# A change to a kernel

A Trainium2 kernel in Tile. Each change is traced through the code before it is run; then its result is given, and at the end why.

## The reference

~~~python
import jax, jax.numpy as jnp
from jax import lax
import numpy as np
D_MODEL = 2048
BATCH = 1
SEQ = 512
DEPTH = 1
D_A = D_MODEL // 2
HEAD_SIZE = 64
N_HEADS_A = D_A // HEAD_SIZE
LORA_W = 64
LORA_A = 64
D_B = D_MODEL // 2
CONV_GROUPS = 16
CONV_WIDTH = 3
N_BRANCH = 2
RMS_EPS = 1e-6
GN_EPS = 64e-5
COLS_A = 3 * D_A + LORA_W + LORA_A
OFF_ZA = COLS_A
OFF_B = OFF_ZA + D_A
OFF_GATE = OFF_B + 4 * D_B
N_IN = OFF_GATE + N_BRANCH * D_MODEL
kernel_name = "hybrid_rwkv7_shortconv_gated_merge"
def rms_norm(x, g):
    xf = x.astype(jnp.float32)
    y = xf * lax.rsqrt(jnp.mean(xf * xf, axis=-1, keepdims=True) + RMS_EPS)
    return (y * g.astype(jnp.float32)).astype(x.dtype)
def shift_time(u, n):
    return jnp.pad(u, ((0, 0), (n, 0), (0, 0)))[:, : u.shape[1]]
def wkv7_scan(r, decay, k, v, kk, b):
    def step(S, inp):
        r_t, w_t, k_t, v_t, kk_t, b_t = inp
        sa = jnp.einsum('bhvk,bhk->bhv', S, -kk_t)
        S = (S * w_t[:, :, None, :]
             + sa[..., None] * b_t[:, :, None, :]
             + v_t[..., None] * k_t[:, :, None, :])
        y_t = jnp.einsum('bhvk,bhk->bhv', S, r_t)
        return S, y_t
    xs = (jnp.swapaxes(r, 0, 1), jnp.swapaxes(decay, 0, 1), jnp.swapaxes(k, 0, 1),
          jnp.swapaxes(v, 0, 1), jnp.swapaxes(kk, 0, 1), jnp.swapaxes(b, 0, 1))
    bsz, _, nh, n = r.shape
    S0 = jnp.zeros((bsz, nh, n, n), jnp.float32)
    _, y = lax.scan(step, S0, xs)
    return jnp.swapaxes(y, 0, 1)
def rwkv7_mix(pa, w0, w2, a0, a2, k_k, k_a, r_k, lnx_g, lnx_b):
    bsz, t, _ = pa.shape
    pa = pa.astype(jnp.float32)
    r = pa[..., :D_A]
    k = pa[..., D_A:2 * D_A]
    v = pa[..., 2 * D_A:3 * D_A]
    xw = pa[..., 3 * D_A:3 * D_A + LORA_W]
    xa = pa[..., 3 * D_A + LORA_W:]
    f = lambda p: p.astype(jnp.float32)
    w_log = -jax.nn.softplus(-(f(w0) + jnp.tanh(xw) @ f(w2))) - 0.5
    decay = jnp.exp(-jnp.exp(w_log))
    a = jax.nn.sigmoid(f(a0) + xa @ f(a2))
    hs = (bsz, t, N_HEADS_A, HEAD_SIZE)
    kk = (k * f(k_k)).reshape(hs)
    kk = kk / jnp.maximum(jnp.sqrt(jnp.sum(kk * kk, axis=-1, keepdims=True)), 1e-12)
    k = k * (1.0 + (a - 1.0) * f(k_a))
    r_h, k_h, v_h = r.reshape(hs), k.reshape(hs), v.reshape(hs)
    b_h = kk * a.reshape(hs)
    y = wkv7_scan(r_h, decay.reshape(hs), k_h, v_h, kk, b_h)
    mu = jnp.mean(y, axis=-1, keepdims=True)
    var = jnp.mean(jnp.square(y - mu), axis=-1, keepdims=True)
    y = ((y - mu) * lax.rsqrt(var + GN_EPS)).reshape(bsz, t, D_A) * f(lnx_g) + f(lnx_b)
    bonus = jnp.sum(r_h * k_h * f(r_k), axis=-1, keepdims=True) * v_h
    return y + bonus.reshape(bsz, t, D_A)
def short_conv_mix(pb, conv_w):
    bg = pb[..., :D_B]
    cg = pb[..., D_B:2 * D_B]
    hb = pb[..., 2 * D_B:]
    u = cg * hb
    y = conv_w[0] * shift_time(u, 2) + conv_w[1] * shift_time(u, 1) + conv_w[2] * u
    return bg * y
def setup_inputs(seed: int = 0) -> dict:
    key = jax.random.key(seed)
    ks = jax.random.split(key, 24)
    L, D = DEPTH, D_MODEL
    nrm = lambda k, s, sc: jax.random.normal(k, s, jnp.float32) * sc
    return {
        "x": nrm(ks[0], (BATCH, SEQ, D), 1.0),
        "c": nrm(ks[1], (BATCH, D), 1.0),
        "ada_w": nrm(ks[2], (L, D, 3 * D), 0.5 * D ** -0.5),
        "ada_b": nrm(ks[3], (L, 3 * D), 0.01),
        "pre_gain": 1.0 + nrm(ks[4], (L, D), 0.05),
        "post_gain": 1.0 + nrm(ks[5], (L, D), 0.05),
        "w_in": nrm(ks[6], (L, D, N_IN), D ** -0.5),
        "mu_shift": jax.random.uniform(ks[7], (L, COLS_A), jnp.float32),
        "w0": nrm(ks[8], (L, D_A), 1.0),
        "w2": nrm(ks[9], (L, LORA_W, D_A), 0.5 * LORA_W ** -0.5),
        "a0": nrm(ks[10], (L, D_A), 0.5),
        "a2": nrm(ks[11], (L, LORA_A, D_A), 0.5 * LORA_A ** -0.5),
        "k_k": 0.85 + nrm(ks[12], (L, D_A), 0.05),
        "k_a": 1.0 + nrm(ks[13], (L, D_A), 0.05),
        "r_k": nrm(ks[14], (L, N_HEADS_A, HEAD_SIZE), 0.1),
        "lnx_gain": 1.0 + nrm(ks[15], (L, D_A), 0.05),
        "lnx_bias": nrm(ks[16], (L, D_A), 0.01),
        "conv_w": nrm(ks[17], (L, CONV_WIDTH, D_B), CONV_WIDTH ** -0.5),
        "p_a": nrm(ks[18], (L, D_A, D), D_A ** -0.5),
        "p_b": nrm(ks[19], (L, D_B, D), D_B ** -0.5),
        "w_out": nrm(ks[20], (L, D, D), D ** -0.5),
    }
def reference(x, c, ada_w, ada_b, pre_gain, post_gain, w_in, mu_shift, w0, w2, a0, a2,
              k_k, k_a, r_k, lnx_gain, lnx_bias, conv_w, p_a, p_b, w_out):
    D = D_MODEL
    c_act = jax.nn.silu(c)
    for l in range(DEPTH):
        mod = c_act @ ada_w[l] + ada_b[l]
        shift = mod[:, None, :D]
        scale = mod[:, None, D:2 * D]
        gate = mod[:, None, 2 * D:]
        h = rms_norm(x, pre_gain[l]) * (1.0 + scale) + shift
        proj = h @ w_in[l]
        pa = proj[..., :COLS_A]
        pa = pa + (shift_time(pa, 1) - pa) * mu_shift[l]
        z_a = proj[..., OFF_ZA:OFF_B]
        pb = proj[..., OFF_B:OFF_B + 3 * D_B]
        z_b = proj[..., OFF_B + 3 * D_B:OFF_GATE]
        g_a = proj[..., OFF_GATE:OFF_GATE + D]
        g_b = proj[..., OFF_GATE + D:]
        y_a = rwkv7_mix(pa, w0[l], w2[l], a0[l], a2[l], k_k[l], k_a[l], r_k[l],
                        lnx_gain[l], lnx_bias[l]).astype(x.dtype)
        y_a = (y_a * jax.nn.silu(z_a)) @ p_a[l]
        y_b = (short_conv_mix(pb, conv_w[l]) * jax.nn.silu(z_b)) @ p_b[l]
        m = jax.nn.sigmoid(g_a) * y_a + jax.nn.sigmoid(g_b) * y_b
        o = m @ w_out[l]
        x = x + gate * rms_norm(o, post_gain[l])
    return x
_drawn_inputs = setup_inputs
def setup_inputs(seed=0):
    import zlib
    import numpy as np
    out = dict(_drawn_inputs(seed))
    spreads = {}
    factors = {'ada_b': 4.421,
     'post_gain': 3.69,
     'w2': 3.985,
     'k_k': 36.959,
     'k_a': 4.656,
     'lnx_gain': 6.495,
     'lnx_bias': 51.062}
    for name, (base, spread) in spreads.items():
        noise = np.random.default_rng([zlib.crc32(name.encode()), seed]).standard_normal(out[name].shape)
        drawn = base * np.exp(spread * noise) if base else spread * noise
        out[name] = __import__('jax').numpy.asarray(drawn.astype(out[name].dtype))
    for name, factor in factors.items():
        out[name] = (out[name] * factor).astype(out[name].dtype)
    return out
~~~

## The kernel

This version passes the check below. Parts that the changes do not touch are left out, as marked.

~~~python
import math
from contextlib import ExitStack
import concourse.bass as bass
import concourse.tile as tile
from concourse import mybir
from concourse._compat import with_exitstack
F32 = mybir.dt.float32
F32R = mybir.dt.float32r
I32 = mybir.dt.int32
AF = mybir.ActivationFunctionType
ALU = mybir.AluOpType
PSUM = bass.MemoryType.PSUM
DRAM = bass.MemoryType.DRAM
P = 128
T = 512
D = 2048
KT = D // P
DA = 1024
NP = DA // P
NH = 2
HS = 64
C = 64
NC = T // C
HB = C // 2
RMS_EPS = 1e-6
GN_EPS = 64e-5
NQ = D // T
NG4 = 4
DECAY = math.exp(-0.5)
MAGIC = 0x5F3759DF
HOP, SURE, SOON, SUM = 0.2, 0.8, 0.5, 0.35
PACE = 106.0
T_R, T_K, T_V, T_LORA, T_ZA, T_BG, T_CG, T_HB, T_ZB, T_GA, T_GB = 0, 8, 16, 24, 25, 33, 41, 49, 57, 65, 81
NT_IN = 97
PRM = {}
# ... lines 36 to 40 left out
NPRM = _n
NY = 3
NYC = 10
NM = 42
NGB, NGA = 16, 14
BANKS = dict(mm=2, pg=2, pc=2, py=1, sm=1)
NR = 4
NTMP = 7
RAW = 4
GROUPS = ((0, 1, 0, 4), (0, 2, 4, 16), (1, 1, 0, 4), (2, 2, 0, 16), (4, 2, 0, 12), (6, 2, 0, 12), (4, 4, 12, 16),
          (8, 4, 0, 12), (12, 4, 0, 12))
NX = 3
NFULL = 2
KREST = 8
NXY = 0
FIRST = (T_R, T_K, T_V, T_LORA) + tuple(t + i for i in range(NX) for t in (T_CG, T_HB, T_BG, T_ZB))
NADA = 6
NOPEN = 3
NSEQ = 2
COST = dict(c=2.36, m=1.1, h=1.0, hi=0.68, lo=1.35, dve=0.72, pool=1.35, rate=380e3, lag=2.2, begin=25.0, late=3.6,
            ahead=0.7)
ALL = {getattr(mybir.EngineType, e) for e in ("PE", "DVE", "Activation", "Pool", "SP")}
@with_exitstack
def trunk(ctx: ExitStack, tc: tile.TileContext, xT_d, x_d, prm_d, crow_d, ada1_d, ada2_d, rows_d, w_d, lora_d, pa_d, pb_d,
          wo_d, out_d):
    nc = tc.nc
    V, A, G, TE, S = nc.vector, nc.scalar, nc.gpsimd, nc.tensor, nc.sync
    cst = ctx.enter_context(tc.tile_pool(name="cst", bufs=1))
    hp = ctx.enter_context(tc.tile_pool(name="hp", bufs=1))
    wp = ctx.enter_context(tc.tile_pool(name="wp", bufs=1))
    ev = ctx.enter_context(tc.tile_pool(name="ev", bufs=1))
    yp = ctx.enter_context(tc.tile_pool(name="yp", bufs=NY))
    dp = ctx.enter_context(tc.tile_pool(name="dp", bufs=2, space=DRAM))
    psp = {"mm": ctx.enter_context(tc.tile_pool(name="psp", bufs=1, space=PSUM))}
    psp["pg"] = psp["mm"]
    def bank(tag, name, n=T):
        return psp[tag].tile([P, T], F32, tag=tag, bufs=BANKS[tag], name=name)[:, 0:n]
    def yslot(name, dt=F32, pool=yp):
        return pool.tile([P, T], dt, tag="ys", name=name)
    prm = cst.tile([P, NPRM], F32, name="prm")
    A.dma_start(prm, prm_d)
    def pc(name, i, n=1):
        o = PRM[name] + i
        return prm[:, o:o + n]
    ident = cst.tile([P, P], F32, name="ident")
    G.memset(ident, 1.0)
    G.affine_select(ident, ident, [[-1, P]], ALU.is_equal, 0.0, base=0, channel_multiplier=1)
    ones = cst.tile([P, C], F32, name="ones")
    G.memset(ones, 1.0)
    hsum = ev.tile([P, T], F32, tag="cv", bufs=1, name="hsum")[:, 0:P]
# ... lines 91 to 93 left out
    hsumr = cst.tile([P, P], F32R, name="hsumr")
    V.tensor_copy(hsumr, hsum)
    gmask = cst.tile([P, P], F32, name="gmask")
# ... lines 97 to 101 left out
    omu = cst.tile([P, 25], F32, name="omu")
    V.tensor_scalar(omu, pc("mu", 0, 25), -1.0, 1.0, ALU.mult, ALU.add)
    hw0 = cst.tile([P, 16], F32, name="hw0")
    V.tensor_scalar(hw0, pc("w0", 0, 16), 0.5, None, ALU.mult)
    oka = cst.tile([P, 8], F32, name="oka")
    V.tensor_scalar(oka, pc("ka", 0, 8), -1.0, 1.0, ALU.mult, ALU.add)
    def hslot(name, dt=F32R):
        return hp.tile([P, T], dt, tag="h", bufs=2 * KT, name=name)
    hH, hL = [None] * KT, [None] * KT
    def rsqrt(y, s, u, it=3):
        V.tensor_scalar(y.bitcast(I32), s.bitcast(I32), 1, None, ALU.logical_shift_right)
        V.tensor_scalar(y.bitcast(I32), y.bitcast(I32), -1, MAGIC, ALU.mult, ALU.add)
        for _ in range(it):
            V.tensor_tensor(u, y, y, ALU.mult)
            V.scalar_tensor_tensor(u, u, -0.5, s, ALU.mult, ALU.mult)
            V.scalar_tensor_tensor(y, u, 1.5, y, ALU.add, ALU.mult)
    def split(H, L, src, eng=G):
        A.activation(H, src, AF.Copy)
        eng.tensor_tensor(L, src, H.bitcast(F32), ALU.subtract)
    def quarter(src, name):
        raw = wp.tile([P, 4, P], F32, tag="raw", bufs=RAW, name=f"raw_{name}")
        S.dma_start(raw, src)
        H = wp.tile([P, 4, P], F32R, tag="wH", bufs=4, name=f"wH_{name}")
        L = wp.tile([P, 4, P], F32R, tag="wL", bufs=4, name=f"wL_{name}")
        split(H, L, raw)
        return H, L
    def three(ps, wH, wL, xH, xL, start, stop):
        TE.matmul(ps, wH, xH, start=start, stop=False)
        TE.matmul(ps, wH, xL, start=False, stop=False)
        TE.matmul(ps, wL, xH, start=False, stop=stop)
    def product(ps, src, rH, rL, name):
        n = len(rH)
        for q in range(n // 4):
            H, L = quarter(src(q), f"{name}_{q}")
            for i in range(4):
                k = 4 * q + i
                three(ps, H[:, i, :], L[:, i, :], rH[k], rL[k], k == 0, k == n - 1)
    cs = cst.tile([P, KT], F32, name="cs")
# ... lines 140 to 142 left out
    first = {}
    mixers = ExitStack()
    gp = mixers.enter_context(tc.tile_pool(name="gp", bufs=4))
    for i in range(1 + NX):
        g4 = gp.tile([P, 4, T], F32, tag="Gm", name=f"firsts{i}")
        first.update({t: g4[:, k, :] for k, t in enumerate(FIRST[4 * i:4 * i + 4])})
    yb_s = dp.tile([NP, P, T], F32, tag="yb", bufs=1, name="yb_s")
    with tc.tile_pool(name="ap", bufs=1) as ap, tc.tile_pool(name="psa", bufs=1, space=PSUM) as psa:
# ... lines 151 to 153 left out
        crow = ap.tile([P, D], F32, tag="ada", bufs=NADA, name="crow")[0:1, :]
        A.dma_start(crow, crow_d)
        ada, accs = {}, {}
        def fetch(j, parts=(0, 1)):
            for i in parts:
                ada[j, i] = ap.tile([P, D], F32, tag="ada", bufs=NADA, name=f"ada{j}_{i}")
                S.dma_start(ada[j, i], ada1_d[j, i])
# ... lines 161 to 167 left out
        def load():
            k0, n, ts = blocks[len(raws)]
            raw = wp.tile([P, 4, P], F32, tag="raw", bufs=RAW, name=f"fraw{k0}_{ts[0]}")
            ts = sorted(ts)
            step = ts[1] - ts[0] if n < 4 else 1
            S.dma_start(raw.rearrange("p (i k) c -> p i k c", k=n),
                        w_d[ts[0]:ts[-1] + 1:step, k0 // 4, :, k0 % 4:k0 % 4 + n, :].rearrange("i p k c -> p i k c"))
            raws.append((raw, {t: n * i for i, t in enumerate(ts)}))
        def halve():
            k0, n, ts = blocks[len(loaded)]
            raw, at = raws[len(loaded)]
            H = wp.tile([P, 4, P], F32R, tag="wH", bufs=4, name=f"fH{k0}_{ts[0]}")
            L = wp.tile([P, 4, P], F32R, tag="wL", bufs=4, name=f"fL{k0}_{ts[0]}")
            split(H, L, raw)
            loaded.append((H, L, at))
# ... lines 183 to 185 left out
        orow = ap.tile([P, P], F32, name="orow")[0:1, :]
        G.memset(orow, 1.0)
        ab1 = ap.tile([P, KT], F32, name="ab1")
        V.tensor_scalar(ab1, pc("ab", KT, KT), 1.0, None, ALU.add)
        V.tensor_tensor(ab1, ab1, pc("pre", 0, KT), ALU.mult)
        cth = ap.tile([P, D], F32, tag="ada", bufs=NADA, name="cth")[0:1, :]
        A.activation(cth, crow, AF.Tanh, scale=0.5)
        V.scalar_tensor_tensor(crow, cth, 1.0, crow, ALU.add, ALU.mult)
        csr = psa.tile([P, D], F32, name="csr")
        def columns(j, i):
            if i == 0:
                accs[j] = ap.tile([P, 2], F32, tag="acc", bufs=3, name=f"acc{j}")
            V.scalar_tensor_tensor(ada[j, i], ada[j, i], 0.5, csr, ALU.mult, ALU.mult, accum_out=accs[j][:, i:i + 1])
        xs, md = {}, {}
        def scales(j):
            md[j] = ap.tile([P, 2], F32, tag="md", bufs=3, name=f"md{j}")
            A.activation(md[j][:, 1:2], accs[j][:, 1:2], AF.Identity, bias=ab1[:, j:j + 1], scale=pc("pre", j))
            A.activation(md[j][:, 0:1], accs[j][:, 0:1], AF.Identity, bias=pc("ab", j))
        def modulate(j, rstd):
            xs[j] = ap.tile([P, T], F32, tag="t", bufs=3, name=f"xs{j}")
            V.scalar_tensor_tensor(xs[j], xT[j], md[j][:, 1:2], rstd, ALU.mult, ALU.mult)
            hH[j], hL[j] = hslot(f"hH{j}"), hslot(f"hL{j}")
            A.activation(hH[j], xs[j], AF.Identity, bias=md[j][:, 0:1])
        def lower(j):
            V.scalar_tensor_tensor(hL[j], xs.pop(j), md[j][:, 0:1], hH[j].bitcast(F32), ALU.add, ALU.subtract)
        pss = bank("mm", "pss")
        for k in range(KT):
            sq = ap.tile([P, T], F32, tag="t", bufs=3, name=f"sq{k}")
# ... lines 214 to 219 left out
        sums = ap.tile([P, T], F32, tag="t", bufs=3, name="sums")
# ... lines 221 to 225 left out
        ms = ap.tile([P, 3, 4], F32, name="ms")
        V.tensor_scalar(ms[:, 0], pst, 1.0 / (32 * D), RMS_EPS, ALU.mult, ALU.add)
        rsqrt(ms[:, 1], ms[:, 0], ms[:, 2])
        rsb = ap.tile([P, 4, P], F32, tag="t", bufs=3, name="rsb")
# ... lines 230 to 238 left out
        rstd = ap.tile([P, T], F32, name="rstd")
# ... lines 240 to 247 left out
        now = COST["begin"]
# ... lines 249 to 255 left out
        done, opened, units, at = 0, [], [], {}
        for b, (k0, n, ts) in enumerate(blocks):
            units += [(b, t, k0, n) for t in ts]
        left = {b: len(ts) for b, (_, _, ts) in enumerate(blocks)}
        def land(size):
            clk["dma"] = max(clk["dma"], now + COST["lag"]) + size / COST["rate"]
            return clk["dma"]
        def begins(e):
            w, j = e
            return max(clk["dve"], lands[j] if w[0] == "c" else at[e])
# ... lines 266 to 297 left out
        def evict(t, k0, ps):
# ... lines 299 to 306 left out
            else:
                c = ap.tile([P, T], F32, tag="s", bufs=3, name=f"fs{k0}_{t}")
# ... lines 309 to 313 left out
        while units or opened:
# ... lines 315 to 332 left out
            if u[5] == n:
                opened.remove(u)
                evict(t, k0, ps)
                left[b] -= 1
                while done < len(blocks) and left[done] == 0:
                    done += 1
        order.__exit__(None, None, None)
    psp["pc"] = psp["py"] = psp["sm"] = ctx.enter_context(tc.tile_pool(name="psq", bufs=1, space=PSUM))
    early = [("b", j, T_GB + j) for j in range(NGB)] + [("a", j, T_GA + j) for j in range(KT - NGA, KT)]
    gate_s = {e[:2]: k for k, e in enumerate(early)}
    th_s = dp.tile([len(early), P, T], F32, tag="th", bufs=1, name="th_s")
    ya_s = dp.tile([NP, P, T], F32, tag="ya", bufs=1, name="ya_s")
    za = {}
    with tc.tile_pool(name="rp", bufs=1) as rp, tc.manual_schedule(engines=ALL):
        now = 0.0
        busy = dict(DVE=0.0, ACT=0.0, POOL=0.0, DMA=0.0, port=0.0)
        sides = []
        def spend(t):
            nonlocal now
            now += t
        def run(eng, cost, f, *args, **kw):
            two = eng in ("POOL", "DVE2")
            e = eng[:3] if eng == "DVE2" else eng
            while busy[e] > now + SOON:
                yield busy[e] - SOON
            f(*args, **kw)
            busy[e] = max(now, busy[e], busy["port"] if two else 0.0) + cost
            if two:
                busy["port"] = busy[e]
            return busy[e] + HOP
        def fetch(size, out, src, fixed=1.9):
            S.dma_start(out, src)
            begin = max(now, busy["DMA"])
            busy["DMA"] = begin + size / 300.0
            return busy["DMA"] + fixed
        books = {tag: [[0.0] for _ in range(n)] for tag, n in BANKS.items()}
        def take(tag, name, n=T):
            while books[tag][0][0] is None or books[tag][0][0] > now:
                yield now + 0.25 if books[tag][0][0] is None else books[tag][0][0]
            books[tag].pop(0)
            book = [None]
            books[tag].append(book)
            return bank(tag, name, n), book
        def four(ps):
            return ps.rearrange("p (a b) -> p a b", a=4)
        def tmp(name, dt=F32):
            return rp.tile([P, T], dt, tag="t", bufs=NTMP, name=name)
        def c3(t):
            return t.rearrange("p (c t) -> p c t", c=NC)
        def two_products(ps, w, H, L):
            TE.matmul(ps, w, H, start=True, stop=False)
            TE.matmul(ps, w, L, start=False, stop=True)
            spend(0.46)
        def slow_rsqrt(eng, cost, y, v, u):
            yield from run("DVE", cost, V.tensor_scalar, y.bitcast(I32), v.bitcast(I32), 1, None, ALU.logical_shift_right)
            yield from run("DVE", cost, V.tensor_scalar, y.bitcast(I32), y.bitcast(I32), -1, MAGIC, ALU.mult, ALU.add)
            for _ in range(3):
                yield from run(eng, cost, V.tensor_tensor, u, y, y, ALU.mult)
                yield from run(eng, cost, V.scalar_tensor_tensor, u, u, -0.5, v, ALU.mult, ALU.mult)
                t = yield from run(eng, cost, V.scalar_tensor_tensor, y, u, 1.5, y, ALU.add, ALU.mult)
            return t
        halves = (slice(0, HS), slice(HS, P))
        hold, rkv, ops = {}, [dict() for _ in range(NP)], [dict() for _ in range(NP)]
        def lerp(dst, ps, i):
            m = ev.tile([P, T], F32, tag="th", bufs=1, name=f"lm{i}")
            t = yield from run("ACT", 0.68, A.activation, m, ps, AF.Copy, scale=pc("mu", i))
            yield t
            yield from run("DVE", 0.72, V.scalar_tensor_tensor, dst[:, 1:T], ps[:, 1:T], omu[:, i:i + 1], m[:, 0:T - 1],
                           ALU.mult, ALU.add)
            t = yield from run("DVE", 0.2, V.tensor_scalar, dst[:, 0:1], ps[:, 0:1], omu[:, i:i + 1], None, ALU.mult)
            return t
        def use_rkv(j, t, ps, book):
            if t // NP == 2:
                pad = rp.tile([P, T + 2 * C], F32, tag="v", bufs=2, name=f"v{t}")
                d = pad[:, C:C + T]
                yield from run("POOL", 0.16, G.memset, pad[:, 0:C], 0.0)
                yield from run("POOL", 0.16, G.memset, pad[:, C + T:], 0.0)
                rkv[j]["vpad"] = pad
            else:
                d = rp.tile([P, T], F32, tag="rk", bufs=2, name=f"rk{t}")
            book[0] = yield from lerp(d, ps, t)
            yield book[0]
            rkv[j]["rkv"[t // NP]] = d
        def evac_z(ps, book, name):
            th = ev.tile([P, T], F32, tag="th", bufs=1, name=f"th_{name}")
            yield (yield from run("ACT", 0.62, A.activation, th, ps, AF.Tanh, scale=0.5))
            o = yslot(name)
            book[0] = yield from run("DVE", 0.69, V.scalar_tensor_tensor, o, th, 1.0, ps, ALU.add, ALU.mult)
            return o
        def use_cg(i, ps, book):
            cg = ev.tile([P, T], F32, tag="cv", bufs=1, name=f"cg{i}")
            book[0] = yield from run("ACT", 0.62, A.activation, cg, ps, AF.Copy)
            hold["cg", i] = cg
        def use_hb(i, ps, book):
            u = ev.tile([P, T], F32, tag="u", bufs=1, name=f"u{i}")
            book[0] = yield from run("DVE", 0.69, V.tensor_tensor, u, ps, hold.pop(("cg", i)), ALU.mult)
            yield book[0]
            v = ev.tile([P, T], F32, tag="cv", bufs=1, name=f"cv{i}")
            yield (yield from run("ACT", 0.73, A.activation, v, u, AF.Copy, scale=pc("cw", 16 + i)))
            yield from run("DVE2", 0.72, V.scalar_tensor_tensor, v[:, 1:T], u[:, 0:T - 1], pc("cw", 8 + i), v[:, 1:T],
                           ALU.mult, ALU.add)
            yield from run("DVE2", 1.0, V.scalar_tensor_tensor, v[:, 2:T], u[:, 0:T - 2], pc("cw", i), v[:, 2:T],
                           ALU.mult, ALU.add)
            hold["cv", i] = v
        def use_bg(i, ps, book):
            book[0] = yield from run("DVE", 0.69, V.tensor_tensor, hold["cv", i], ps, hold["cv", i], ALU.mult)
        def use_zb(i, ps, book):
            yb = yield from evac_z(ps, book, f"yb{i}")
            t = yield from run("DVE2", 0.7, V.scalar_tensor_tensor, yb, hold.pop(("cv", i)), 0.5, yb, ALU.mult, ALU.mult)
            yield t
            fetch(256, yb_s[i], yb)
        def use_conv(i, t, f, ps, book):
            if i < NX:
                book[0] = yield from run("DVE", 0.69, V.tensor_tensor, first[t], ps, first[t], ALU.add)
                yield book[0]
                ps, book = first[t], [None]
            yield from f(i, ps, book)
            if i < NX and f is use_zb:
                at["extra"] += 1
        def use_za(j, ps, book):
            za[j] = yield from evac_z(ps, book, f"za{j}")
        def use_gate(k, ps, book):
            th = yslot(f"th{k}")
            book[0] = yield from run("ACT", 0.62, A.activation, th, ps, AF.Tanh, scale=0.5)
            yield book[0]
            fetch(256, th_s[k], th)
        USES = ((T_CG, use_cg), (T_HB, use_hb), (T_BG, use_bg), (T_ZB, use_zb))
        due = []
        def uses():
            while True:
                while not due:
                    yield now + 0.3
                due[0][0] = max(due[0][0], now)
                yield due[0][0]
                yield from due.pop(0)[1]
        keep = rp.tile([P, NC // 4, C], F32, name="keep")
        laH = [rp.tile([P, T], F32R, name=f"laH{i}") for i in range(2)]
        laL = rp.tile([P, T], F32R, name="laL")
        wz = rp.tile([P, 2, P], F32R, name="wz")
        BKs = [rp.tile([P, NC, 2, P], F32, name="BK0"), None]
        GG = rp.tile([P, 2, NC, P], F32, name="GG0")
        XB = rp.tile([P, NC, P], F32, name="XB")
        SB = rp.tile([P, 2, P], F32, name="SB")
        UB = rp.tile([P, P], F32, name="UB")
        rooms = {}
        def zeros():
            yield from run("POOL", 0.2, G.memset, keep, 1.0)
            yield from run("POOL", 0.2, G.memset, keep[:, :, 0:1], 0.0)
            for z, t in ((BKs[0], 1.9), (XB, 1.0), (SB, 0.3), (UB, 0.2)):
                yield from run("POOL", t, G.memset, z, 0.0)
            at["zeros"] = 1
        def room_of(name, zero=False):
            if name not in rooms:
                rooms[name] = gp.tile([P, 2, NC, P], F32, tag="Gm", name=name)
                if zero:
                    yield (yield from run("POOL", 1.0, G.memset, rooms[name][:, 0], 0.0))
            return rooms[name][:, 0], rooms[name][:, 1]
# ... lines 490 to 501 left out
                yield from run("POOL", 1.3, G.tensor_tensor, laL[b, :], la[b, :], laH[i][b, :].bitcast(F32), ALU.subtract)
# ... lines 503 to 508 left out
        def lowrank(ps, w, i):
            TE.matmul(ps, w, laH[i], start=True, stop=False)
            TE.matmul(ps, wz[:, i], laL, start=False, stop=True)
            spend(0.46)
        def prepare(j, got, out):
            n = f"_{j}"
            wa = rp.tile([P, 2, P], F32R, tag="wa", name="wa" + n)
# ... lines 516 to 523 left out
                t = yield from run("POOL", 0.46, G.tensor_tensor, wa[o, i], raw[o, 0, i], raw[o, 1, i], ALU.subtract)
# ... lines 525 to 533 left out
            yield from run("DVE", 0.55, V.tensor_scalar, lw, lw, -0.5 * DECAY, -0.5 * DECAY, ALU.mult, ALU.add)
# ... lines 535 to 540 left out
            dec = rp.tile([P, NC, C + 1], F32, tag="dec", name="dec" + n)
# ... lines 542 to 545 left out
            end = rp.tile([P, NC], F32, tag="end", bufs=3, name="end" + n)
            yield from run("ACT", 0.22, A.activation, end.unsqueeze(2), dec[:, :, C:C + 1], AF.Copy)
            yield from run("DVE", 0.55, V.tensor_scalar, a, a, 0.5, 0.5, ALU.mult, ALU.add)
# ... lines 549 to 555 left out
            yield SURE + (yield from run("POOL", 1.3, G.tensor_tensor, sL, sq, sH.bitcast(F32), ALU.subtract))
# ... lines 557 to 559 left out
            book[0] = yield from run("DVE", 0.69, V.tensor_scalar, sq, psk, 1e-24, None, ALU.max)
            kk = tmp("kk" + n)
            u = tmp("u" + n)
            yield from run("POOL", 0.82, G.tensor_scalar, u, a, pc("ka", j), oka[:, j:j + 1], ALU.mult, ALU.add)
# ... lines 564 to 569 left out
            if j == 1:
                BKs[1] = gp.tile([P, NC, 2, P], F32, tag="Gm", name="BK1")
                yield (yield from run("POOL", 1.9, G.memset, BKs[1], 0.0))
            AR = rp.tile([P, NC, P], F32, tag="AR", bufs=2, name="AR" + n)
            BK = BKs[j % 2]
# ... lines 575 to 588 left out
            yield SURE + (yield from run("POOL", 1.3, G.tensor_tensor, bL, kr, bH.bitcast(F32), ALU.subtract))
# ... lines 590 to 594 left out
            bon = rp.tile([P, T], F32, tag="bon", bufs=2, name="bon" + n)
            book[0] = yield from run("DVE", 0.69, V.tensor_tensor, bon, psb, vv, ALU.mult)
            out.update(bon=bon)
        def invert(j, AR, out, made, **_):
            n = f"_{j}"
            yield made + SURE
            GB, GK = (yield from room_of("GG")) if j % 2 else (GG[:, 0], GG[:, 1])
            BK = BKs[j % 2]
# ... lines 603 to 609 left out
                    book[0] = yield from run("DVE", 0.7, V.tensor_tensor, g[:, c0:c0 + 4, :], four(pg),
                                             gmask.unsqueeze(1).to_broadcast([P, 4, P]), ALU.mult)
# ... lines 612 to 616 left out
            NB = NH * NC * 2
            s1 = dp.tile([NH * NC, 2, HB, HB], F32, tag="s1", name="s1" + n)
# ... lines 619 to 622 left out
            M = rp.tile([P, NC * P], F32, tag="M", name="M" + n)
            wide = lambda r: M[r:r + NB].rearrange("p (a b) -> p a b", a=HB)
            part = lambda i, h: M[blk[h][1], i * NC * HB:(i + 1) * NC * HB].rearrange("p (c t) -> p c t", c=NC)
            X, XT = wide(0), wide(C)
            TT = M.rearrange("p (a b) -> p a b", a=HB)
            Xg = rp.tile([P, HB, HB // NG4], F32, tag="Xg", name="Xg" + n)
# ... lines 629 to 636 left out
            for s in range(HB - 1):
                m, u = HB - 1 - s, s // NG4 + 1
                w = rp.tile([P, 76], F32, tag="invt", name=f"invt{n}_{s}")[:, 0:m * u].rearrange(
# ... lines 640 to 648 left out
            s2 = dp.tile([NH * NC, 2, HB, HB], F32, tag="s2", name="s2" + n)
            s3 = dp.tile([NH * NC, 2, HB, HB], F32, tag="s3", name="s3" + n)
# ... lines 651 to 687 left out
        def chunks(j, AR, GB, GK, bon, end, vpad, solved, **_):
# ... lines 689 to 693 left out
            BK = BKs[j % 2]
# ... lines 695 to 766 left out
            st = rp.tile([P, 4, NC], F32, tag="st", name="st" + n)
# ... lines 768 to 770 left out
            yield from run("DVE", 0.69, V.tensor_reduce, m, yt, mybir.AxisListType.X, ALU.add)
            yield from run("DVE", 0.17, V.tensor_scalar, m, m, 1.0 / HS, None, ALU.mult)
            yield (yield from run("DVE2", 0.7, V.tensor_tensor, yt, yt, m.unsqueeze(2).to_broadcast([P, NC, C]), ALU.subtract))
            yield (yield from run("ACT", 0.63, A.activation, y2, yt, AF.Square))
            yield from run("DVE", 0.69, V.tensor_reduce, s, y2, mybir.AxisListType.X, ALU.add)
            yield from run("DVE", 0.17, V.tensor_scalar, s, s, 1.0 / HS, GN_EPS, ALU.mult, ALU.add)
# ... lines 777 to 789 left out
            yield (yield from run("POOL", 1.3, G.tensor_tensor, y, y, bon, ALU.add))
# ... lines 791 to 804 left out
        def room(j):
            return at["ops"] >= j and (j < NR - 2 or j - (NR - 2) in turned)
        def order():
            while triples or convs or gates or waiting:
                if triples and at["extra"] == NX - NFULL and (triples[0][1] != T_K or room(triples[0][0])):
                    j, t = triples.pop(0)
                    begun.add(j)
                    yield t + j, 0, lambda *ps, j=j, t=t: use_rkv(j, t + j, *ps)
                elif gates and gates[0] <= at["chunks"] + (0 if convs else 1):
                    j = gates.pop(0)
                    yield T_ZA + j, 0, lambda *ps, j=j: use_za(j, *ps)
                elif convs:
                    t, f, i = convs.pop(0)
                    yield t, KREST if i < NX else 0, lambda *ps, i=i, t=t, f=f: use_conv(i, t, f, *ps)
                elif waiting:
                    b, j, t = waiting.pop(0)
                    yield t, 0, lambda *ps, k=gate_s[b, j]: use_gate(k, *ps)
                else:
                    yield None
        def loader():
            for tile in order():
                if tile is None:
                    yield now + 0.5
                    continue
                t, k0, use = tile
                rec = []
                tiles.append((t, k0, use, rec))
                for q in range(k0 // 4, KT // 4):
                    while raw_book[0][0] is None or raw_book[0][0] > now:
                        yield now + 0.25 if raw_book[0][0] is None else raw_book[0][0]
                    raw_book.pop(0)
                    book = [None]
                    raw_book.append(book)
                    raw = wp.tile([P, 4, P], F32, tag="raw", bufs=RAW, name=f"raw_c{t}_{q}")
                    land = fetch(256, raw, w_d[t, q])
                    raws.append((raw, land, book, rec, f"c{t}_{q}"))
                while len(tiles) > 1:
                    yield now + 0.5
            tiles.append(None)
        def high():
            while True:
                while not raws:
                    yield now + 0.25
                raw, land, book, rec, name = raws.pop(0)
                yield land
                while part_book[0][0] is None or part_book[0][0] > now:
                    yield now + 0.25 if part_book[0][0] is None else part_book[0][0]
                part_book.pop(0)
                done = [None]
                part_book.append(done)
                H = wp.tile([P, 4, P], F32R, tag="wH", bufs=4, name=f"wH_{name}")
                t = yield from run("ACT", 0.63, A.activation, H, raw, AF.Copy)
                parts.append((t, H, raw, book, rec, done, name))
        def low():
            while True:
                while not parts:
                    yield now + 0.25
                t, H, raw, book, rec, done, name = parts.pop(0)
                yield t
                L = wp.tile([P, 4, P], F32R, tag="wL", bufs=4, name=f"wL_{name}")
                book[0] = yield from run("POOL", 1.3, G.tensor_tensor, L, raw, H.bitcast(F32), ALU.subtract)
                rec.append((H, L, book[0], done))
        def dense():
            while True:
                while not tiles:
                    yield False
                if tiles[0] is None:
                    return
                t, k0, use, rec = tiles[0]
                while books["mm"][0][0] is None or books["mm"][0][0] > now:
                    yield False
                ps, book = next_of(take("mm", f"ps_c{t}"))
                for q in range(k0 // 4, KT // 4):
                    while len(rec) <= q - k0 // 4 or rec[q - k0 // 4][2] > now:
                        yield False
                    H, L, _, done = rec[q - k0 // 4]
                    for i in range(4):
                        k = 4 * q + i
                        three(ps, H[:, i, :], L[:, i, :], hH[k], hL[k], k == k0, k == KT - 1)
                        spend(0.681)
                        if i == 3:
                            done[0] = now
                        yield True
                tiles.pop(0)
                due.append([now + SUM, use(ps, book)])
        def next_of(g):
            try:
                next(g)
            except StopIteration as e:
                return e.value
            raise AssertionError
        def side(name, behind, make):
            for j in range(NP):
                while not behind(j):
                    yield now + 0.3
                yield from make(j)
                at[name] = j + 1
        def paced(j):
            return j in begun and now >= (j - 1) * PACE and at["low"]
        due.append([0.0, use_rkv(0, T_K, first[T_K], [None])])
        due.append([0.0, lowrank_operands()])
        for t in (T_V, T_R):
            due.append([0.0, use_rkv(0, t, first[t], [None])])
        for i in range(NFULL):
            for t, f in USES:
                due.append([0.0, f(i, first[t + i], [None])])
        sides = [[g, 0.0] for g in (
            high(), low(), loader(), uses(),
            side("chunks", lambda j: "solved" in ops[j] and "bon" in ops[j], lambda j: chunks(j, **ops[j])),
            side("ops", paced, lambda j: prepare(j, rkv[j], ops[j])),
            side("inv", lambda j: at["made"] > j, lambda j: invert(j, out=ops[j], **ops[j])),
            zeros())]
        stream, idle = dense(), 0.0
        while stream or any(sd[0] for sd in sides[4:]) or due:
            for sd in sides:
                while sd[0] and sd[1] <= now:
                    try:
                        sd[1] = next(sd[0])
                    except StopIteration:
                        sd[0] = None
            if stream:
                try:
                    if not next(stream):
                        spend(0.1)
                        idle += 0.1
                except StopIteration:
                    stream = None
            else:
                spend(0.1)
    mixers.close()
    with tc.tile_pool(name="mp", bufs=1) as mp, tc.tile_pool(name="yc", bufs=NYC) as yc:
        def mslot(name, dt=F32):
            return mp.tile([P, T], dt, tag="ms", bufs=NM, name=name)
        def tanh_gate(j, tg, name, slot):
            ps1 = bank("mm", f"pg_{name}{j}")
            product(ps1, lambda q: w_d[tg + j, q], hH, hL, f"g{name}{j}")
            th = slot(f"th_{name}{j}")
            A.activation(th, ps1, AF.Tanh, scale=0.5)
            return th
        def gated(j, tg, p_d, yH, yL, name):
            if (name, j) in held:
                th = held.pop((name, j))
            elif (name, j) in gate_s:
                th = ev.tile([P, T], F32, tag=("th", "cv")[j % 2], bufs=1, name=f"th_{name}{j}")
                S.dma_start(th, th_s[gate_s[name, j]])
            else:
                th = tanh_gate(j, tg, name, lambda nm: ev.tile([P, T], F32, tag="th", bufs=1, name=nm))
            ps2 = bank("pg", f"py_{name}{j}")
            product(ps2, lambda q: p_d[j, q], yH, yL, f"p{name}{j}")
            return th, ps2
# ... lines 955 to 962 left out
        onesr = mp.tile([P, P], F32R, name="onesr")
# ... lines 964 to 966 left out
        def gate_load(e):
            rows[e] = mslot(f"gr{e}")
            S.dma_start(rows[e], ada2_d[e % KT, :, e // KT * T:(e // KT + 1) * T])
        def gate_add(e):
            n, kk = e // KT, e % KT
            if kk:
                V.scalar_tensor_tensor(gsum[n], rows.pop(e), cs[:, kk:kk + 1], gsum[n], ALU.mult, ALU.add)
            else:
                gsum[n] = mslot("gsum") if n == NQ - 1 else bank(("pc", "pc", "mm")[n], f"gsum{n}")
                V.tensor_scalar(gsum[n], rows.pop(e), cs[:, 0:1], None, ALU.mult)
        def gate_split(n):
            gates[n] = mslot(f"gH{n}", F32R), mslot(f"gL{n}", F32R)
            row = gsum.pop(n)
            V.tensor_copy(gates[n][0], row)
            V.tensor_tensor(gates[n][1], row, gates[n][0].bitcast(F32), ALU.subtract)
        def gate_row(n):
            rr = [yslot(f"row{n}_{i}", pool=yc) for i in range(2)]
            for i in range(2):
                S.dma_start(rr[i], rows_d[i:i + 1, n * T:(n + 1) * T].to_broadcast([P, T]))
            pg = bank("pg" if n == 2 else "sm", f"pgate{n}")
            gH, gL = gates.pop(n)
            TE.matmul(pg, onesr, gH, start=True, stop=False)
            TE.matmul(pg, onesr, gL, start=False, stop=True)
            gg[n] = mslot(f"gg{n}")
            V.tensor_tensor(gg[n], pg, rr[0], ALU.add)
            V.tensor_tensor(gg[n], gg[n], rr[1], ALU.mult)
        def at_place(i):
            return (2 * i, 2 * i + 1) if i < KT else (KT + i,)
        def gate_step(i):
            if i - 2 in ENDS:
                gate_row(ENDS.index(i - 2))
            if i >= 2:
                for e in at_place(i - 2):
                    if e < NQ * KT:
                        gate_add(e)
            for e in at_place(i):
                if e < NQ * KT:
                    gate_load(e)
            if i in ENDS:
                gate_split(ENDS.index(i))
        ENDS = [max(i for i in range(3 * KT) if (n + 1) * KT - 1 in at_place(i)) + 3 for n in range(NQ)]
# ... lines 1008 to 1016 left out
        for i in range(NP):
            if i < NP - 1:
                ya = ev.tile([P, T], F32, tag=("cv", "u")[i % 2], bufs=1, name=f"ya{i}")
# ... lines 1020 to 1022 left out
            H = yslot(f"aH{i}", F32R, yc)
            L = yslot(f"aL{i}", F32R) if i < NY - 1 else mslot(f"aL{i}", F32R)
# ... lines 1025 to 1027 left out
        mH, mL, mm = [None] * KT, [None] * KT, {}
        def low(j):
            V.scalar_tensor_tensor(mL[j], mm.pop(j), 0.5, mH[j].bitcast(F32), ALU.mult, ALU.subtract)
        for i, j in enumerate((1, 0) + tuple(range(2, KT))):
# ... lines 1032 to 1035 left out
            mm[j] = ev.tile([P, T], F32, tag="u", bufs=1, name=f"mm{j}")
# ... lines 1037 to 1043 left out
        ssq = cst.tile([P, 4, NQ], F32, name="ssq")
        def wo(n, k, last):
            raw = mslot(f"wo{n}_{k}") if last else wp.tile([P, T], F32, tag="raw", bufs=RAW, name=f"wo{n}_{k}")
            S.dma_start(raw, wo_d[k, :, n * T:(n + 1) * T])
            if last:
                H, L = hslot(f"oH{k}"), hslot(f"oL{k}")
            else:
                H = wp.tile([P, T], F32R, tag="wH", bufs=4, name=f"oH{n}_{k}")
                L = wp.tile([P, T], F32R, tag="wL", bufs=4, name=f"oL{n}_{k}")
            split(H, L, raw, V if last else G)
            return H, L
        def osum(i, n, ps):
            sq = ev.tile([P, T], F32, tag="th", bufs=1, name=f"osq{i}_{n}")
            A.activation(sq, ps, AF.Square, accum_out=ssq[:, i, n:n + 1])
        def omm(ps, i, k, W):
            m0 = slice(i * P, (i + 1) * P)
            three(ps, mH[k][:, m0], mL[k][:, m0], W[0], W[1], k == 0, k == KT - 1)
        for n in range(NQ - 1):
            tags = ("pc", "pc", "py", "sm") if n % 2 == 0 else ("mm", "mm", "pg", "pg")
            pso = [bank(tags[i], f"po{n}_{i}") for i in range(4)]
            for k in range(KT):
                W = wo(n, k, False)
# ... lines 1066 to 1074 left out
        for i in range(4):
            rs = cst.tile([P, 4], F32, tag="rs", bufs=2, name=f"ors{i}")
# ... lines 1077 to 1085 left out
            og = ev.tile([P, T], F32, tag=("u", "cv")[i % 2], bufs=1, name=f"ol{i}")
# ... lines 1087 to 1096 left out
_INS = ["xT", "x", "prm", "crow", "ada1", "ada2", "rows", "w", "lora", "pa", "pb", "wo"]
def _lay(x, c, ada_w, ada_b, pre_gain, post_gain, w_in, mu_shift, w0, w2, a0, a2, k_k, k_a, r_k, lnx_gain, lnx_bias,
         conv_w, p_a, p_b, w_out):
    import numpy as np
    def cols(v):
        return np.asarray(v).reshape(-1, P).T
    def quarters(w):
        w = np.asarray(w)
        k, n = w.shape
        return w.reshape(k // T, 4, P, n // P, P).transpose(3, 0, 2, 1, 4)
    ada = np.asarray(ada_w)[0]
    ab = np.asarray(ada_b)[0]
    return {
# ... lines 1110 to 1118 left out
        "lora": np.stack([np.tile(np.asarray(v)[0], (2, 1)).reshape(P, NP, P) for v in (w2, a2)], axis=2).transpose(
# ... lines 1120 to 1124 left out
def kernel(**inputs):
# ... lines 1126 to 1133 left out
    for name in _INS:
        a = _np.ascontiguousarray(laid[name])
        arrays[f"in_{name}_dram"] = a
        args.append(nc.dram_tensor(f"in_{name}_dram", a.shape, _mybir.dt.from_np(a.dtype), kind="ExternalInput").ap())
    args.append(nc.dram_tensor("out_0_dram", (T, D), _mybir.dt.float32, kind="ExternalOutput").ap())
# ... lines 1139 to 1143 left out
~~~

## The check

Each version is built for the chip and then run in the instruction-level simulator with its race detector on. The run must end, and the outputs must be finite and agree with the reference within bounds. A version can fail by a data race, a semaphore race, a deadlock, NaN or inf, wrong values, a read of memory that it has not written, or a refusal by the build. The simulator fills memory that was never written with NaN and refuses most reads of bytes that still belong to an earlier tile. Tile gives a tile its slot at its first write; tiles of one tag take their slots in the order in which the code first writes them, while other ready work may be reordered; a deadlock over slots is found when the kernel is built.

## Change 1, to the kernel above

~~~diff
--- before.py
+++ after.py
@@ -28,7 +28,7 @@
 NG4 = 4
 DECAY = math.exp(-0.5)
 MAGIC = 0x5F3759DF
-HOP, SURE, SOON, SUM = 0.2, 0.8, 0.5, 0.35
+HOP, SURE, SOON, SUM = 0.2, 0.6, 1.2, 0.35
 PACE = 106.0
 T_R, T_K, T_V, T_LORA, T_ZA, T_BG, T_CG, T_HB, T_ZB, T_GA, T_GB = 0, 8, 16, 24, 25, 33, 41, 49, 57, 65, 81
 NT_IN = 97
@@ -345,7 +345,7 @@
     za = {}
     with tc.tile_pool(name="rp", bufs=1) as rp, tc.manual_schedule(engines=ALL):
         now = 0.0
-        busy = dict(DVE=0.0, ACT=0.0, POOL=0.0, DMA=0.0, port=0.0)
+        busy, port = dict(DVE=0.0, ACT=0.0, POOL=0.0, DMA=0.0), []
         sides = []
         def spend(t):
             nonlocal now
@@ -356,9 +356,16 @@
             while busy[e] > now + SOON:
                 yield busy[e] - SOON
             f(*args, **kw)
-            busy[e] = max(now, busy[e], busy["port"] if two else 0.0) + cost
+            t = max(now, busy[e])
             if two:
-                busy["port"] = busy[e]
+                while port and port[0][1] <= now:
+                    port.pop(0)
+                for b, c in port:
+                    if b < t + cost and t < c:
+                        t = c
+                port.append((t, t + cost))
+                port.sort()
+            busy[e] = t + cost
             return busy[e] + HOP
         def fetch(size, out, src, fixed=1.9):
             S.dma_start(out, src)
@@ -414,10 +421,9 @@
             yield book[0]
             rkv[j]["rkv"[t // NP]] = d
         def evac_z(ps, book, name):
-            th = ev.tile([P, T], F32, tag="th", bufs=1, name=f"th_{name}")
-            yield (yield from run("ACT", 0.62, A.activation, th, ps, AF.Tanh, scale=0.5))
             o = yslot(name)
-            book[0] = yield from run("DVE", 0.69, V.scalar_tensor_tensor, o, th, 1.0, ps, ALU.add, ALU.mult)
+            yield (yield from run("ACT", 0.62, A.activation, o, ps, AF.Tanh, scale=0.5))
+            book[0] = yield from run("DVE", 0.69, V.scalar_tensor_tensor, o, o, 1.0, ps, ALU.add, ALU.mult)
             return o
         def use_cg(i, ps, book):
             cg = ev.tile([P, T], F32, tag="cv", bufs=1, name=f"cg{i}")
@@ -441,13 +447,10 @@
             t = yield from run("DVE2", 0.7, V.scalar_tensor_tensor, yb, hold.pop(("cv", i)), 0.5, yb, ALU.mult, ALU.mult)
             yield t
             fetch(256, yb_s[i], yb)
-        def use_conv(i, t, f, ps, book):
-            if i < NX:
-                book[0] = yield from run("DVE", 0.69, V.tensor_tensor, first[t], ps, first[t], ALU.add)
-                yield book[0]
-                ps, book = first[t], [None]
-            yield from f(i, ps, book)
-            if i < NX and f is use_zb:
+        def rest_of(i, t, f, ps, book):
+            book[0] = yield from run("DVE", 0.69, V.tensor_tensor, first[t], ps, first[t], ALU.add)
+            due.append([book[0], f(i, first[t], [None])])
+            if f is use_zb:
                 at["extra"] += 1
         def use_za(j, ps, book):
             za[j] = yield from evac_z(ps, book, f"za{j}")
@@ -457,14 +460,13 @@
             yield book[0]
             fetch(256, th_s[k], th)
         USES = ((T_CG, use_cg), (T_HB, use_hb), (T_BG, use_bg), (T_ZB, use_zb))
-        due = []
-        def uses():
+        soon, due = [], []
+        def uses(what):
             while True:
-                while not due:
+                while not what:
                     yield now + 0.3
-                due[0][0] = max(due[0][0], now)
-                yield due[0][0]
-                yield from due.pop(0)[1]
+                yield what[0][0]
+                yield from what.pop(0)[1]
         keep = rp.tile([P, NC // 4, C], F32, name="keep")
         laH = [rp.tile([P, T], F32R, name=f"laH{i}") for i in range(2)]
         laL = rp.tile([P, T], F32R, name="laL")
@@ -815,7 +817,10 @@
                     yield T_ZA + j, 0, lambda *ps, j=j: use_za(j, *ps)
                 elif convs:
                     t, f, i = convs.pop(0)
-                    yield t, KREST if i < NX else 0, lambda *ps, i=i, t=t, f=f: use_conv(i, t, f, *ps)
+                    if i < NX:
+                        yield t, KREST, lambda *ps, i=i, t=t, f=f: rest_of(i, t, f, *ps)
+                    else:
+                        yield t, 0, lambda *ps, i=i, f=f: f(i, *ps)
                 elif waiting:
                     b, j, t = waiting.pop(0)
                     yield t, 0, lambda *ps, k=gate_s[b, j]: use_gate(k, *ps)
@@ -836,7 +841,7 @@
                     book = [None]
                     raw_book.append(book)
                     raw = wp.tile([P, 4, P], F32, tag="raw", bufs=RAW, name=f"raw_c{t}_{q}")
-                    land = fetch(256, raw, w_d[t, q])
+                    land = fetch(256, raw, w_d[t, q]) if now else fetch(0, raw, w_d[t, q], 0.0)
                     raws.append((raw, land, book, rec, f"c{t}_{q}"))
                 while len(tiles) > 1:
                     yield now + 0.5
@@ -880,13 +885,16 @@
                     H, L, _, done = rec[q - k0 // 4]
                     for i in range(4):
                         k = 4 * q + i
-                        three(ps, H[:, i, :], L[:, i, :], hH[k], hL[k], k == k0, k == KT - 1)
-                        spend(0.681)
-                        if i == 3:
-                            done[0] = now
-                        yield True
+                        for w, x in ((H, hH), (H, hL), (L, hH)):
+                            TE.matmul(ps, w[:, i, :], x[k], start=(k == k0 and x is hH and w is H),
+                                      stop=(k == KT - 1 and w is L))
+                            spend(0.227)
+                            if i == 3 and w is L:
+                                done[0] = now
+                            yield True
                 tiles.pop(0)
-                due.append([now + SUM, use(ps, book)])
+                what = due if t < T_LORA or T_BG <= t < T_GA and not k0 else soon
+                what.append([now + SUM, use(ps, book)])
         def next_of(g):
             try:
                 next(g)
@@ -909,13 +917,13 @@
             for t, f in USES:
                 due.append([0.0, f(i, first[t + i], [None])])
         sides = [[g, 0.0] for g in (
-            high(), low(), loader(), uses(),
+            high(), low(), loader(), uses(soon), uses(due),
             side("chunks", lambda j: "solved" in ops[j] and "bon" in ops[j], lambda j: chunks(j, **ops[j])),
             side("ops", paced, lambda j: prepare(j, rkv[j], ops[j])),
             side("inv", lambda j: at["made"] > j, lambda j: invert(j, out=ops[j], **ops[j])),
             zeros())]
         stream, idle = dense(), 0.0
-        while stream or any(sd[0] for sd in sides[4:]) or due:
+        while stream or any(sd[0] for sd in sides[5:]) or due or soon:
             for sd in sides:
                 while sd[0] and sd[1] <= now:
                     try:
~~~

### Trace

1. Hunks in order.
- H1: SURE 0.6, SOON 1.2; modelled time only.
- H2, H3: `busy["port"]` becomes an interval list; modelled time only.
- H4: `evac_z` drops its "th" tile; Tanh writes `o` (tag "ys", NY = 3), then `o` is updated in place.
- H5: `use_conv` becomes `rest_of`; the add into `first[t]` runs, and `f` is appended to `due`; `at["extra"]` counts earlier.
- H6: two queues, `soon` and `due`, each with its own `uses` generator.
- H7: `order()` hands out `rest_of` for i < NX, `f` directly otherwise.
- H8: loads at `now == 0` are modelled as landing at once.
- H9: `three` unrolled with a yield after each matmul on bank "mm"; the routing to `due` or `soon`.
- H10: indices of `sides` and the loop condition.

2. H1 to H3, H8. They change only the emission order inside `tc.manual_schedule(engines=ALL)`. Tile still generates the semaphores from tile accesses, so a raw quarter modelled as landed at 0.0 is still waited for by `A.activation(H, raw)`. `fetch(0, ...)` still executes `S.dma_start(out, src)` with the same operands. The "raw", "wH" and "mm" slots remain guarded by books set after the last reader is emitted.

3. H4. `A.activation(o, ps, Tanh, 0.5)` writes all of `o` [128, 512] fp32, then `o = (o + 1) * ps`. Same value as before. The output covers its input exactly, with at most one PSUM input. `book[0]` is still set after the last read of `ps`. The "ys" slot is now taken one instruction earlier, on ACT. For za[j], the release comes in `chunks`, whose deciding lines are left out; this stays a possible slot deadlock.

4. H9, matmul flags. For each k the order is (H,hH), (H,hL), (L,hH), as in `three`. `start` is true only at k == k0 for the first; `stop` only at k = 15 for the third. For k0 = 8: q = 2, 3, k = 8 to 15, start at k = 8. `done[0]` is set after the last use of L at i == 3. Other sides may now emit matmuls between the three; those use "pg", "pc", "py", "sm" banks, so no `first_mm` clears this bank's bits. Closed by separate PSUM tiles.

5. H9, routing. Precedence: `t < T_LORA or (T_BG <= t < T_GA and not k0)`. With T_BG = 33, T_CG = 41, T_HB = 49, T_ZB = 57, T_GA = 65:
- r, k, v (t < 24): `due`.
- conv tiles with k0 = 0 (33 to 64): `due`.
- conv rest tiles (k0 = 8, i = 2): `soon`.
- za (25 to 32) and gates (65 up): `soon`.

6. "th" in `ev` (bufs 1). With two generators, could both hold it? After H4 the only user in this phase is `lerp`, always on `due`, one at a time. No overlap.

7. "cv" and "u" (bufs 1). `use_cg`, `use_hb`, `use_bg`, `use_zb` must run in that order per i, with no other i between. For i = 0, 1 they are in the initial `due` list. For i = 2, `soon` runs `rest_of` in FIFO order and appends cg2, hb2, bg2, zb2 in order. For i ≥ 3 `dense` appends straight to `due`. Question: can cg3 be appended before zb2? zb2 is appended when `rest_of` finishes its `run`, about 0.35 plus the DVE backlog after its tile ends. The next k0 = 0 tile needs 48 × 0.227 = 10.9 time units. Two "mm" books also limit the lead. The DVE backlog is capped near SOON plus one cost for waiting callers, so zb2 comes first. An order fault would also raise a KeyError on `hold`, not pass silently.

8. `at["extra"]`. NX − NFULL = 1, so triples start once `rest_of` of zb2 has added. Before, this waited for the whole `use_zb(2)`. Triples write "rk" (bufs 2) and "v" (bufs 2) through `use_rkv` on `due`, which is FIFO behind zb2. So the order of those writes relative to the conv uses is kept. The weight loads and matmuls start earlier. The `room(j)` guard for T_K is unchanged; for v and r the order of `triples` and `turned` is left out.

9. `first[t]` and the "Gm" slots. `gp` has bufs 4 and four firsts tiles: firsts0 (r, k, v, lora), firsts1 to 3 (conv i = 0, 1, 2). `BK1` (in `prepare(1)`) and the rooms take a "Gm" slot with no book. Each needs a firsts tile released, and the readers must sit earlier on in-order queues. `paced(1)` needs `1 in begun`, `now >= 0` and `at["low"]`. `begun.add(1)` happens when the first triple is popped, now as early as `rest_of(zb2)`. Previously this meant all 8 + 4 uses of firsts1 to 3 were emitted. Now only the add is emitted. How far has `due` got? Four rest tiles take 4 × 24 × 0.227 = 21.8 units at least. The initial `due` holds three lerps (about 2 each), `lowrank_operands` and eight conv uses (about 8 per i), roughly 25 units. firsts0 is read first in that list and is released by then. `BK1`'s memset comes in `prepare(1)` after k of head pair 1 is used, if the left-out lines wait on `got`; that use stands in `due` behind zb2. The printed lines 556, 560 and 561 work on `sq` and `kk`, which need k. So all four firsts are read before `BK1`.

10. "ys" pressure across the two queues. za[j] is handed out when `gates[0] <= at["chunks"] + (0 if convs else 1)`, so at most za[j] and za[j+1] live; with convs left, one. yb (on `due`) and gate `th` (on `soon`) are released by their store DMA, emitted right after. While convs remain: za, yb, and one more slot. After convs: two za plus one `th`; the last yb7 may still be on `due` when `soon` writes za[j+1]. Worst case: za[j], yb7, za[j+1], then `th` for a gate a full tile (10.9 units) later, by which time yb7's store is emitted. Whether `chunks` takes a further "ys" slot is left out. In the earlier order yb7's store preceded za[j+1]; now za[j+1] can be first written before yb7: za[j], za[j+1], yb7 make three slots, which fit.

11. H10. `sides[5:]` is chunks, ops, inv, zeros: correct after the inserted generator. Could the loop end with a use half-emitted? `what.pop(0)` empties the queue while its generator runs. If chunks finished first and the last item were a gate: `use_gate` does `run`, `yield book[0]`, then `fetch(th_s[k])`, which would be dropped, leaving `th_s[k]` unwritten. The same pop stands in the earlier code, but timing has changed. There are 30 early gates, 8 za, 21 triples and 20 convs: about 80 tiles × 10.9 = 870 units. Chunks are paced at 106 per j: `prepare(7)` starts at 636 or later, and triples take priority. The stream may end near or after chunks(7), since za7 has priority over `waiting`. This depends on left-out timing: if chunks end later, all is emitted. PACE × 8 = 848 is close to 870, so it is open, not shown to fail.

12. Weighing. No fault is certain on every schedule. Possible ones, in order: a slot deadlock at build on "ys" or "Gm" from the new emission order (steps 3, 9, 10), then an unwritten `th_s` at the loop's end (step 11). The riskiest new access is the in-place `o` with the earlier "ys" slot, bounded by the `gates[0] <= at["chunks"] + ...` line. The forecast is a pass.

Verdict before the run: it passes the check (chance of passing: 62 in 100).

### Result

The version produced NaN or inf.

~~~text
NonfiniteError: th_s_1753 has 65536 nan elements, 100%
~~~

## Trying a fix

Step 11 found this: 65536 is 128 × 512, one `th_s` slot, whose store the loop likely dropped. `early` holds 18 gates, not 30. The entry must stay in its queue until its use ends; mending `uses` covers `soon` and `due`.

~~~diff
--- before.py
+++ after.py
@@ -467,5 +467,6 @@
                     yield now + 0.3
                 yield what[0][0]
-                yield from what.pop(0)[1]
+                yield from what[0][1]
+                what.pop(0)
         keep = rp.tile([P, NC // 4, C], F32, name="keep")
         laH = [rp.tile([P, T], F32R, name=f"laH{i}") for i in range(2)]
~~~

With the entry left at the head, `due or soon` stays true until `use_gate` has emitted its `fetch` into `th_s[k]`. Appends go to the tail, so the later `pop(0)` removes the finished entry. No tile is added. The risks are a left-out line that tests `due` for emptiness and a wrong value that the NaN hid; both look small against one missing slot. Chance of passing: 88 in 100.

The patched version passed the check.

The pass confirms the cause: one moved `pop(0)`, and the slot gets written. The count of 18 gates above is wrong: with `NGB, NGA = 16, 14`, `early` holds 16 + 14 = 30, as step 11 has it. It is a cure, since the loop now outlasts each use. Nothing of the change is given up and no order between instructions is asked for beyond what the earlier emission intended; the same line covers the `yb_s` store of `use_zb`. No left-out line upset the new emptiness test. The patched version was not run on a chip.

## Why change 1 failed

The rule comes from the code: a generator emits only while the main loop calls `next` on it, so that loop's condition must count a use that has begun. The earlier kernel popped the same way; nothing but modelled timing protected it, likely a side still running at the last gate use. The store is missing from the instruction stream, so a chip would load stale DRAM as a gate and give wrong output.

The trace in hindsight. Step 11 named the mechanism, then left it "open, not shown to fail", and step 12 ranked it below slot deadlocks that no printed line showed. A confident pass needed a line that keeps a side alive past the last gate use; none is printed.

Its sums settle nothing. With its 30 gates, and its other counts assumed, 30 + 8 + 21 + 20 = 79 full tiles × 48 × 0.227 is about 861, and four rest tiles of 5.4 make about 883, stalls left out. The 848 is only PACE × 8: `paced` holds back the side "ops" alone, `paced(7)` opens at 636 at the earliest, and no printed line gives the end of chunks.

The patched version keeps the "ys" and "Gm" code and passed, so those deadlocks were not faults. Step 7's backstop, "An order fault would also raise a KeyError on `hold`", is false for the case it asks about: `hold` is keyed by i, so cg3 ahead of zb2 raises none and shows only as a conflict over the single "cv" slot.

To carry over. When a change retimes a generator-driven emission loop, check that its exit condition stays true until every popped generator has emitted the work after its last yield. An exit that rests only on modelled timing should count against a pass.
